# A change to a kernel

A Trainium2 kernel in Tile for eight cores. Each change is traced through the code before it is run; then its result is given, and at the end why.

## The inputs

From the reference program:

~~~python
D_MODEL = 1024
BATCH = 1
SEQ = 1024
DEPTH = 1
CHUNK = 64
N_MEM = 256
EPS = 1e-6
ROPE_THETA = 10000.0
NEG = -1e30
A_HEADS = 4
A_DK = 64
A_DV = 2 * A_DK
A_QK_W = A_HEADS * 2 * A_DK
A_WIDTH = A_HEADS * A_DV
Q_BLOCK = 128
B_HEADS = 8
B_DH = 64
B_WIDTH = B_HEADS * B_DH
B_LEFT_CHUNKS = 8
B_MAX_REL = 256
X_HEADS = 4
X_DH = D_MODEL // X_HEADS
D_FF = -(-(8 * D_MODEL) // (3 * 256)) * 256
OFF_QA = 0
OFF_KA = OFF_QA + A_QK_W
OFF_VA = OFF_KA + A_QK_W
OFF_QB = OFF_VA + A_WIDTH
OFF_KB = OFF_QB + B_WIDTH
OFF_VB = OFF_KB + B_WIDTH
OFF_GA = OFF_VB + B_WIDTH
OFF_GB = OFF_GA + D_MODEL
IN_COLS = OFF_GB + D_MODEL
kernel_name = "hybrid_diffattn_chunkband_memxattn_swiglu"
_drawn_inputs = setup_float32
def setup_float32(seed: int = 0) -> dict:
    key = jax.random.key(0)
    ks = jax.random.split(key, 24)
    nrm = lambda k, shape, sc: jax.random.normal(k, shape, jnp.float32) * sc
    gain = lambda k, shape: 1.0 + 0.05 * jax.random.normal(k, shape, jnp.float32)
    L = DEPTH
    return {
        "x": nrm(ks[0], (BATCH, SEQ, D_MODEL), 1.0),
        "mem": nrm(ks[1], (BATCH, N_MEM, D_MODEL), 1.0),
        "norm_mix_g": gain(ks[2], (L, D_MODEL)),
        "w_in": nrm(ks[3], (L, D_MODEL, IN_COLS), D_MODEL ** -0.5),
        "lam_q1": nrm(ks[4], (L, A_DK), 0.1),
        "lam_k1": nrm(ks[5], (L, A_DK), 0.1),
        "lam_q2": nrm(ks[6], (L, A_DK), 0.1),
        "lam_k2": nrm(ks[7], (L, A_DK), 0.1),
        "subln_g": gain(ks[8], (L, A_DV)),
        "rel_bias": nrm(ks[9], (L, B_HEADS, 2 * B_MAX_REL + 1), 0.1),
        "w_up_a": nrm(ks[10], (L, A_WIDTH, D_MODEL), A_WIDTH ** -0.5),
        "w_up_b": nrm(ks[11], (L, B_WIDTH, D_MODEL), B_WIDTH ** -0.5),
        "w_out": nrm(ks[12], (L, D_MODEL, D_MODEL), D_MODEL ** -0.5),
        "norm_cross_g": gain(ks[13], (L, D_MODEL)),
        "norm_mem_g": gain(ks[14], (L, D_MODEL)),
        "w_cq": nrm(ks[15], (L, D_MODEL, D_MODEL), D_MODEL ** -0.5),
        "w_ckv": nrm(ks[16], (L, D_MODEL, 2 * D_MODEL), D_MODEL ** -0.5),
        "w_co": nrm(ks[17], (L, D_MODEL, D_MODEL), D_MODEL ** -0.5),
        "norm_ffn_g": gain(ks[18], (L, D_MODEL)),
        "w_gate_up": nrm(ks[19], (L, D_MODEL, 2 * D_FF), D_MODEL ** -0.5),
        "w_down": nrm(ks[20], (L, D_FF, D_MODEL), D_FF ** -0.5),
        "norm_final_g": gain(ks[21], (D_MODEL,)),
    }
def setup_float32(seed=0):
    import zlib
    import numpy as np
    out = dict(_drawn_inputs(seed))
    spreads = {}
    factors = {'lam_k1': 4.019,
     'lam_q2': 4.261,
     'rel_bias': 8.0,
     'norm_cross_g': 8.0,
     'norm_mem_g': 7.287,
     'norm_ffn_g': 8.0}
    for name, (base, spread) in spreads.items():
        noise = np.random.default_rng([zlib.crc32(name.encode()), seed]).standard_normal(out[name].shape)
        drawn = base * np.exp(spread * noise) if base else spread * noise
        out[name] = __import__('jax').numpy.asarray(drawn.astype(out[name].dtype))
    for name, factor in factors.items():
        out[name] = (out[name] * factor).astype(out[name].dtype)
    return out
def setup_inputs():
    return {k: jnp.asarray(v).astype(jnp.bfloat16) for k, v in setup_float32(0).items()}
~~~

## The kernel

This version passes the check below.

~~~python
import numpy as np
import ml_dtypes
from concourse import mybir, bass
I32 = mybir.dt.int32
BF = mybir.dt.bfloat16
H = mybir.dt.float16
FR = mybir.dt.float32r
F32 = mybir.dt.float32
ACTF = mybir.ActivationFunctionType
ALU = mybir.AluOpType
AX = mybir.AxisListType
NEG = -1e30
EPS = 1e-6
LAM_INIT = 0.8 - 0.6
def input_shard_spec():
    return {"rel_bias": (None, ("core_a", "core_b", "hbm"), None)}
def _consts():
    eye = np.eye(128, dtype=np.float32)
    anti = eye[::-1].copy()
    mask = np.zeros((128, 128), np.float32)
    mask[:64, 64:] = NEG
    cm = np.concatenate([eye, anti, mask], axis=1).astype(ml_dtypes.bfloat16)
    inv = 1.0 / (10000.0 ** (np.arange(0, 64, 2, dtype=np.float32) / 64))
    ang = np.arange(1024, dtype=np.float32)[None, :] * inv[:, None]
    c, s = np.cos(ang), np.sin(ang)
    tab = np.stack([np.concatenate([c, c], 0), np.concatenate([s, -s], 0)], axis=1)
    return cm, np.ascontiguousarray(tab).astype(np.float16)
def kernel(tc, ins, outs):
    nc = tc.nc
    G8 = [list(range(8))]
    out = outs[0]
    x, mem, w_in = ins["x"], ins["mem"], ins["w_in"]
    cm_np, tab_np = _consts()
    cm_d = nc.inline_tensor(cm_np, name="cm_const")
    tab_d = nc.inline_tensor(tab_np, name="tab_const")
    def kp(w, n0=None, n1=None):
        a = w[0].rearrange("(k p) n -> p k n", p=128)
        return a if n0 is None else a[:, :, n0:n1]
    P = tc.tile_pool(name="P", bufs=1)
    pp = P.__enter__()
    PS = tc.tile_pool(name="PS", bufs=1, space=bass.MemoryType.PSUM)
    ps = PS.__enter__()
    def big():
        return ps.tile([128, 1024], F32, tag="big", bufs=3, name="big")
    def sm():
        return ps.tile([128, 512], F32, tag="sm", bufs=2, name="sm")
    def pst(dt):
        return ps.tile([128, 1024], dt, tag="sm", bufs=2, name="pst")
    def wtile(name, dt=BF):
        return pp.tile([128, 8, 1024], dt, tag="W", bufs=8, name=name)
    hT = wtile("hT")
    xall = wtile("xall")
    Win = wtile("Win")
    WinB, WinH = Win[:], Win[:].bitcast(H)
    W_qk, W_vv, W_kv = WinH[:, :, 0:256], WinH[:, :, 256:448], WinH[:, :, 704:960]
    W_ups, W_out, W_cq, W_co = (wtile(n) for n in ("W_ups", "W_out", "W_cq", "W_co"))
    CH = [(i * 512, min(512, 2816 - i * 512)) for i in range(6)]
    W_gu = {}
    Gr = pp.tile([128, 8, 256], H, name="Gr")
    yAr = pp.tile([128, 8, 128], H, name="yAr")
    yBr = pp.tile([128, 8, 64], H, name="yBr")
    KVr = pp.tile([128, 8, 512], H, name="KVr")
    rs_all = pp.tile([128, 8, 1], F32, name="rs_all")
    cm = pp.tile([128, 384], BF, name="cm")
    ident, anti, maskA = cm[:, 0:128], cm[:, 128:256], cm[:, 256:384]
    id16 = pp.tile([128, 128], H, name="id16")
    id2 = pp.tile([128, 128], BF, name="id2")
    id2h = pp.tile([128, 128], H, name="id2h")
    zero = pp.tile([128, 128], H, name="zero")
    ones = pp.tile([128, 128], H, name="ones")
    onec = pp.tile([128, 1], BF, name="onec")
    grow = pp.tile([32, 128], BF, name="grow")
    gf = pp.tile([128, 4, 8], F32, name="gf")
    gh = pp.tile([128, 8], F32, name="gh")
    xoT = pp.tile([128, 8, 128], BF, name="xoT")
    x1T = pp.tile([128, 8, 128], H, name="x1T")
    subg = pp.tile([128, 1], BF, name="subg")
    subf = pp.tile([128, 1], F32, name="subf")
    gfin = pp.tile([128, 1024], BF, name="gfin")
    lamt = pp.tile([128, 4, 64], BF, name="lamt")
    lam = pp.tile([128, 8], F32, name="lam")
    EN = mybir.EngineType
    MS = tc.manual_schedule(engines={EN.PE, EN.Activation, EN.DVE, EN.SP, EN.Pool})
    MS.__enter__()
    col = tc.collective(replica_groups=G8, shared_outs=[rs_all[:], Gr[:], yAr[:], yBr[:], KVr[:]], sems=5)
    cc = col.__enter__()
    EP = tc.tile_pool(name="E", bufs=1)
    ep = EP.__enter__()
    tab = ep.tile([64, 2, 1024], H, name="tab")
    rb = ep.tile([128, 1024], H, name="rb")
    x_own = ep.tile([128, 1024], BF, tag="xo", name="x_own")
    rs_own = ep.tile([128, 1], F32, name="rs_own")
    e1 = ep.tile([1, 768], BF, name="e1")
    TB = ep.tile([128, 640], BF, name="TB")
    QA = ep.tile([128, 1024], H, name="QA")
    KA = ep.tile([128, 1024], H, name="KA")
    QB = ep.tile([128, 1024], H, name="QB")
    KB = ep.tile([128, 1024], H, name="KB")
    NMA = ep.tile([128, 8, 65], H, name="NMA")
    NMB = ep.tile([128, 8], H, name="NMB")
    VV = ep.tile([128, 8, 194], H, name="VV")
    yB_s = ep.tile([128, 8, 64], H, name="yB_s")
    mraw = xall[:, 0:2, :]
    mT = xall[:, 2:4, :].rearrange("p a (b f) -> p (a b) f", f=256)
    rbm = ep.tile([128, 256], H, name="rbm")
    DR = tc.tile_pool(name="DR", bufs=1, space=bass.MemoryType.DRAM)
    dr = DR.__enter__()
    extd = dr.tile([1, 768], BF, name="extd")
    gated = dr.tile([8, 16], H, name="gated")
    gate32 = dr.tile([1, 1], F32, name="gate32")
    nc.scalar.dma_start(out=cm[:], in_=cm_d[:, :])
    pid_a = nc.scalar.partition_id()
    nc.scalar.dma_start(out=x_own[:], in_=x[0, bass.ds(pid_a * 128, 128), :])
    for i, n in enumerate(["norm_mix_g", "norm_mem_g", "norm_cross_g", "norm_ffn_g"]):
        nc.gpsimd.dma_start(out=grow[i * 8:(i + 1) * 8, :], in_=ins[n][0].rearrange("(k p) -> k p", p=128))
    nc.gpsimd.dma_start(out=e1[:, 0:384], in_=ins["rel_bias"][0, :, 129:513])
    nc.gpsimd.dma_start(out=tab[:], in_=tab_d[:, :, :])
    for t in range(3):
        nc.sync.dma_start(out=xall[:, t, :], in_=x[0, t * 128:(t + 1) * 128, :])
    pid = nc.sync.partition_id()
    nc.sync.dma_start(out=xall[:, 3, :], in_=x[0, 384:512, :])
    wi = w_in[0].rearrange("(k p) n -> p k n", p=128)
    for i, off in enumerate([0, 1536, 512, 2048]):
        nc.sync.dma_start(out=WinB[:, :, i * 64:(i + 1) * 64], in_=wi[:, :, bass.ds(pid * 64 + off, 64)])
    def load_w(W, n):
        for a in (0, 2, 4, 6):
            nc.sync.dma_start(out=W[:, a:a + 2, :], in_=kp(ins[n])[:, a:a + 2, :])
    def load_gu(j):
        o, n = CH[j]
        W_gu[j] = wtile(f"W_gu{j}").rearrange("p k (u n) -> p k u n", u=2)
        for u in range(2):
            for a in (0, 4):
                nc.sync.dma_start(out=W_gu[j][:, a:a + 4, u, 0:n], in_=kp(ins["w_gate_up"], u * 2816 + o, u * 2816 + o + n)[:, a:a + 4])
    epst = pp.tile([128, 2], F32, name="epst")
    nc.vector.memset(ones[:], 1.0)
    nc.vector.memset(onec[:], 1.0)
    nc.vector.memset(epst[:, 0:1], EPS)
    nc.vector.memset(epst[:, 1:2], 4 * EPS)
    nc.vector.memset(QA[:], 0.0)
    nc.vector.memset(KA[:], 0.0)
    nc.vector.memset(QB[:], 0.0)
    nc.vector.memset(KB[:], 0.0)
    nc.gpsimd.memset(KA[64:65, :], 1.0)
    nc.gpsimd.memset(KB[0:1, :], 1.0)
    nc.vector.memset(NMA[:], 0.0)
    nc.vector.memset(VV[:, :, 0:1], 1.0)
    nc.vector.memset(VV[:, :, 193:194], 1.0)
    nc.vector.tensor_copy(id16[:], ident)
    pool = {"s": ep}
    def rsqrt_(y, m, eps, n=1):
        w = pool["s"].tile([128, 3, n], F32, tag="nw", bufs=3, name="nw")
        wi_ = w[:].bitcast(I32)
        nc.vector.tensor_scalar(w[:, 0], m, 256.0 * eps, None, ALU.add)
        nc.vector.tensor_scalar(wi_[:, 1], wi_[:, 0], 1, None, ALU.logical_shift_right)
        nc.vector.tensor_scalar(wi_[:, 1], wi_[:, 1], -1.0, float(0x5F3759DF), ALU.mult, ALU.add)
        for c in (3.0, 12.0):
            dst = w[:, 1] if c == 3.0 else y
            if n == 1:
                nc.vector.scalar_tensor_tensor(w[:, 2], w[:, 1], w[:, 0], w[:, 1], ALU.mult, ALU.mult)
            else:
                nc.vector.tensor_tensor(w[:, 2], w[:, 1], w[:, 1], ALU.mult)
                nc.vector.tensor_tensor(w[:, 2], w[:, 2], w[:, 0], ALU.mult)
            nc.vector.scalar_tensor_tensor(dst, w[:, 2], c, w[:, 1], ALU.subtract, ALU.mult)
    def transp(src, dst, ev):
        p = pst(BF)
        for k in range(8):
            nc.tensor.transpose(p[:, k * 128:(k + 1) * 128], src[:, k * 128:(k + 1) * 128], ident)
        pr = p[:].rearrange("p (k f) -> p k f", k=8)
        if ev == "dve":
            nc.vector.tensor_copy(dst[:, :, :], pr)
        else:
            nc.scalar.copy(dst[:, :, :], pr)
    ms0 = ep.tile([128, 8], F32, name="ms0")
    nc.scalar.activation(ms0[:, 7:8], epst[:, 1:2], ACTF.Sqrt)
    pqk = {}
    dgs = ep.tile([128, 8, 128], H, tag="ys", name="dgs")
    def proj(half, blk):
        hs = slice(half * 512, half * 512 + 512)
        p = pqk[half, blk] = big()
        for k in range(8):
            nc.tensor.matmul(p[:, 0:512], W_qk[:, k, blk * 128:(blk + 1) * 128], hT[:, k, hs], start=(k == 0), stop=(k == 7))
    def warm(n):
        p = sm()
        for _ in range(n):
            nc.tensor.matmul(p[:], QA[:, 0:128], QA[:, 0:512], start=True, stop=True)
    warm(6)
    for t in range(3):
        transp(xall[:, t, :], hT[:, :, t * 128:(t + 1) * 128], "dve" if t == 1 else "act")
        if t == 2:
            pgf = sm()
            nc.tensor.matmul(pgf[:, 0:32], grow[:], ident[0:32, 0:32], start=True, stop=True)
            nc.vector.tensor_copy(gf[:].rearrange("p a k -> p (a k)"), pgf[:, 0:32])
            nc.vector.tensor_copy(e1[:, 384:768], e1[:, 383:384].to_broadcast([1, 384]))
            nc.vector.tensor_scalar(e1[:], e1[:], 8.0, None, ALU.mult)
    nc.scalar.activation(big()[:], x_own[:], ACTF.Square, scale=1.0 / 32, accum_out=ms0[:, 0:1])
    nc.scalar.activation(ms0[:, 1:2], ms0[:, 0:1], ACTF.Sqrt, bias=epst[:, 0:1])
    nc.vector.reciprocal(rs_own[:], ms0[:, 1:2])
    nc.scalar.activation(ms0[:, 6:7], epst[:, 1:2], ACTF.Exp)
    inc = cc.remote_dma_broadcast_einops(rs_all[:], rs_own[:], remote_sem=cc.sems[4], repeat="R p f -> S p R f")
    cc.wait_inc(cc.sems[4], inc, acquire=[rs_all[:]])
    nc.sync.dma_start(out=gate32[0:1, 0:1], in_=rs_own[0:1, :])
    for t in range(4, 8):
        nc.sync.dma_start(out=xall[:, t, :], in_=x[0, t * 128:(t + 1) * 128, :])
    nc.sync.dma_start(out=WinB[:, :, 256:384], in_=wi[:, :, bass.ds((pid // 2) * 128 + 1024, 128)])
    nc.sync.dma_start(out=WinB[:, :, 384:448], in_=wi[:, :, bass.ds(pid * 64 + 2560, 64)])
    nc.sync.dma_start(out=extd[:], in_=e1[:])
    wk = ins["w_ckv"][0].rearrange("(k p) n -> p k n", p=128)
    ea = extd[:]
    nc.sync.dma_start(out=TB[:], in_=bass.AP(tensor=ea.tensor, offset=ea.offset, ap=[[1, 128], [1, 640]]))
    nc.sync.dma_start(out=WinB[:, :, 448:576], in_=wi[:, :, bass.ds(pid * 128 + 3072, 128)])
    nc.sync.dma_start(out=WinB[:, :, 576:704], in_=wi[:, :, bass.ds(pid * 128 + 4096, 128)])
    for t in range(2):
        nc.sync.dma_start(out=mraw[:, t, :], in_=mem[0, t * 128:(t + 1) * 128, :])
    nc.sync.dma_start(out=WinB[:, :, 704:832], in_=wk[:, :, bass.ds(pid * 128, 128)])
    nc.sync.dma_start(out=WinB[:, :, 832:960], in_=wk[:, :, bass.ds(pid * 128 + 1024, 128)])
    for i, n in enumerate(["w_up_a", "w_up_b"]):
        for a in (0, 2):
            nc.sync.dma_start(out=W_ups[:, i * 4 + a:i * 4 + a + 2, :], in_=kp(ins[n])[:, a:a + 2, :])
    load_w(W_out, "w_out")
    load_w(W_cq, "w_cq")
    load_w(W_co, "w_co")
    load_gu(0)
    transp(xall[:, 3, :], hT[:, :, 384:512], "dve")
    for k in range(8):
        nc.vector.tensor_scalar(W_qk[:, k], WinB[:, k, 0:256], gf[:, 0, k:k + 1], None, ALU.mult)
    cosT, sinT = tab[:, 0], tab[:, 1]
    raw = {}
    def rcopy(half, blk):
        raw[half, blk] = ep.tile([128, 512], H, tag="raw", bufs=2, name="raw")
        nc.scalar.copy(raw[half, blk][:], pqk[half, blk][:, 0:512])
    def rope(half, blk):
        hs = slice(half * 512, half * 512 + 512)
        A, B = ((QA, QB), (KA, KB))[blk]
        p = raw[half, blk]
        if blk == 0:
            rbb = rb[0:64, hs].unsqueeze(1).to_broadcast([64, 2, 512])
            nc.vector.tensor_tensor(tab[:, :, hs], tab[:, :, hs], rbb, ALU.mult)
        r1 = ep.tile([64, 512], H, tag="r1", name="r1")
        r2 = ep.tile([64, 512], H, tag="r2", name="r2")
        nc.vector.tensor_tensor(r1[:], p[0:64, :], cosT[:, hs], ALU.mult)
        nc.vector.tensor_tensor(r2[0:32, :], p[32:64, :], sinT[32:64, hs], ALU.mult)
        nc.vector.tensor_tensor(r2[32:64, :], p[0:32, :], sinT[0:32, hs], ALU.mult)
        nc.vector.tensor_tensor(A[0:64, hs], r1[:], r2[:], ALU.add)
        nc.gpsimd.tensor_tensor(B[64:128, hs], p[64:128, :], rb[64:128, hs], ALU.mult)
    warm(5)
    proj(0, 0)
    rcopy(0, 0)
    for t in range(8):
        nc.vector.tensor_scalar(dgs[:, t], id16[:], rs_all[:, t], None, ALU.mult)
    transp(xall[:, 4, :], hT[:, :, 512:640], "act")
    transp(xall[:, 5, :], hT[:, :, 640:768], "dve")
    p = big()
    for hh in range(2):
        nc.tensor.matmul(p[:, hh * 512:(hh + 1) * 512], ones[:], dgs[:, hh * 4:hh * 4 + 4, :], start=True, stop=True)
    nc.scalar.copy(rb[:], p[:])
    transp(xall[:, 6, :], hT[:, :, 768:896], "act")
    transp(xall[:, 7, :], hT[:, :, 896:1024], "dve")
    proj(0, 1)
    yA_s = ep.tile([128, 8, 128], H, tag="ys", name="yA_s")
    rsm = ep.tile([128, 2], F32, name="rsm")
    dgm = ep.tile([128, 2, 128], H, name="dgm")
    def mem_stats():
        for t in range(2):
            nc.scalar.activation(xall[:, 5, :], mraw[:, t, :], ACTF.Square, scale=0.5, accum_out=ms0[:, t + 2:t + 3])
    def mem_rstd():
        rsqrt_(rsm[:], ms0[:, 2:4], EPS, 2)
        for t in range(2):
            nc.vector.tensor_scalar(dgm[:, t], id16[:], rsm[:, t:t + 1], None, ALU.mult)
    def vv_scale(ks):
        for k in ks:
            nc.scalar.activation(W_vv[:, k], WinB[:, k, 256:448], ACTF.Copy, scale=gf[:, 0, k:k + 1])
    rope(0, 0)
    rcopy(0, 1)
    vv_scale(range(0, 5))
    rope(0, 1)
    proj(1, 0)
    rcopy(1, 0)
    rope(1, 0)
    proj(1, 1)
    vv_scale(range(5, 8))
    rcopy(1, 1)
    nc.gpsimd.memset(zero[:], 0.0)
    nc.gpsimd.tensor_scalar(id2h[:], ident, 2.0, None, ALU.mult)
    nc.gpsimd.tensor_scalar(id2[:], ident, 2.0, None, ALU.mult)
    nc.gpsimd.tensor_scalar(gh[:], gf[:, 2, :], 0.5, None, ALU.mult)
    nc.gpsimd.dma_start(out=subg[:], in_=ins["subln_g"][0].rearrange("(p o) -> p o", o=1))
    for i, n in enumerate(["lam_q1", "lam_k1", "lam_q2", "lam_k2"]):
        nc.gpsimd.dma_start(out=lamt[:, i, :], in_=ins[n][0:1, :].to_broadcast([128, 64]))
    nc.gpsimd.dma_start(out=gfin[:], in_=ins["norm_final_g"].rearrange("(o d) -> o d", o=1).to_broadcast([128, 1024]))
    PTA = [ep.tile([128, 1024 - 128 * kt], H, name=f"PTA{kt}") for kt in range(8)]
    def pieces(lo, hi, step=512):
        c = lo
        while c < hi:
            n = min(hi, (c // step + 1) * step)
            yield c, n
            c = n
    def max_A(t):
        w = (t + 1) * 128
        p = big()
        for a, b in pieces(0, w):
            nc.tensor.matmul(p[:, a:b], QA[:, t * 128:(t + 1) * 128], KA[:, a:b], start=True, stop=(b != w))
        nc.tensor.matmul(p[:, w - 128:w], ident, maskA, start=False, stop=True)
        nc.vector.tensor_reduce(NMA[:, t, 64:65], p[:, 0:w], AX.X, ALU.max, negate=True)
    def max_B(t):
        k0 = max(0, t - 4)
        w = (t + 1 - k0) * 128
        p = big()
        for a, b in pieces(0, w):
            nc.tensor.matmul(p[:, a:b], QB[:, t * 128:(t + 1) * 128], KB[:, k0 * 128 + a:k0 * 128 + b], start=True, stop=False)
        for kt in range(k0, t + 1):
            d = t - kt
            o = (kt - k0) * 128
            nc.tensor.matmul(p[:, o:o + 128], TB[:, d * 128:(d + 1) * 128], anti, start=False, stop=(o + 128 == w or (o + 128) % 512 == 0))
        nc.vector.tensor_reduce(NMB[:, t:t + 1], p[:, 0:w], AX.X, ALU.max, negate=True)
    def v_proj(t):
        p = sm()
        for i in range(2):
            for k in range(8):
                nc.tensor.matmul(p[:, i * 192:i * 192 + 192], hT[:, k, (t + i) * 128:(t + i + 1) * 128], W_vv[:, k, :], start=(k == 0), stop=(k == 7))
        for i in range(2):
            nc.scalar.activation(VV[:, t + i, 1:193], p[:, i * 192:i * 192 + 192], ACTF.Copy, scale=rs_all[:, t + i])
    def aug_A(hq):
        p = sm()
        for i in range(4):
            t = hq * 4 + i
            nc.tensor.matmul(p[0:65, i * 128:(i + 1) * 128], NMA[:, t, :], ident, start=True, stop=True)
        nc.scalar.copy(QA[64:65, hq * 512:(hq + 1) * 512], p[64:65, :])
    def aug_B(hq):
        p = sm()
        for i in range(4):
            t = hq * 4 + i
            nc.tensor.matmul(p[0:1, i * 128:(i + 1) * 128], NMB[:, t:t + 1], ident, start=True, stop=True)
        nc.scalar.copy(QB[0:1, hq * 512:(hq + 1) * 512], p[0:1, :])
    def mem_T(t):
        transp(mraw[:, t, :], mT[:, :, t * 128:(t + 1) * 128], "act")
    def mem_rb():
        p = sm()
        nc.tensor.matmul(p[:, 0:256], ones[:], dgm[:], start=True, stop=True)
        nc.scalar.copy(rbm[:], p[:, 0:256])
    def mem_kv_mm():
        p = big()
        for k in range(8):
            nc.tensor.matmul(p[:, 0:256], W_kv[:, k, 0:128], mT[:, k, :], start=(k == 0), stop=(k == 7))
        p2 = big()
        for t in range(2):
            for k in range(8):
                nc.tensor.matmul(p2[:, t * 128:(t + 1) * 128], mT[:, k, t * 128:(t + 1) * 128], W_kv[:, k, 128:256], start=(k == 0), stop=(k == 7))
        return p, p2
    def mem_kv_ev(p, p2):
        KV_s = ep.tile([128, 512], H, tag="xo", name="KV_s")
        for t in range(2):
            nc.scalar.activation(KV_s[:, 256 + t * 128:384 + t * 128], p2[:, t * 128:(t + 1) * 128], ACTF.Copy, scale=rsm[:, t:t + 1])
        nc.vector.tensor_tensor(KV_s[:, 0:256], p[:, 0:256], rbm[:], ALU.mult)
        inc = cc.remote_dma_broadcast_einops(KVr[:], KV_s[:], remote_sem=cc.sems[3], repeat="R p f -> S p R f")
        cc.wait_inc(cc.sems[3], inc, acquire=[KVr[:]])
    max_A(0)
    max_A(1)
    rope(1, 1)
    v_proj(0)
    nc.vector.memset(TB[0:64, 0:64], NEG)
    nc.vector.memset(TB[64:128, 576:640], NEG)
    max_A(2)
    max_A(3)
    v_proj(2)
    max_A(4)
    v_proj(4)
    max_A(5)
    for k in range(8):
        nc.vector.tensor_scalar(WinH[:, k, 448:704], WinB[:, k, 448:704], gf[:, 0, k:k + 1], None, ALU.mult)
    v_proj(6)
    PTB = []
    def PTB_tiles():
        lo = ep.tile([128, 3, 640], H, name="PTB_lo")
        PTB.extend(lo[:, kt, :] for kt in range(3))
        PTB.extend(ep.tile([128, 128 * (min(kt + 4, 7) - kt + 1)], H, name=f"PTB{kt}") for kt in range(3, 8))
        G.append(ep.tile([128, 8, 256], H, name="G_s"))
    G = []
    def st_A(kt):
        w = 1024 - kt * 128
        p = big()
        for a, b in pieces(0, w):
            nc.tensor.matmul(p[:, a:b], KA[:, kt * 128:(kt + 1) * 128], QA[:, kt * 128 + a:kt * 128 + b], start=True, stop=(a != 0))
        nc.tensor.matmul(p[:, 0:128], maskA, ident, start=False, stop=True)
        nc.scalar.activation(PTA[kt][:, :], p[:, 0:w], ACTF.Exp, scale=0.125)
    def st_B(kt):
        w = 128 * (min(kt + 4, 7) - kt + 1)
        p = big()
        for a, b in pieces(0, w):
            nc.tensor.matmul(p[:, a:b], KB[:, kt * 128:(kt + 1) * 128], QB[:, kt * 128 + a:kt * 128 + b], start=True, stop=False)
            nc.tensor.matmul(p[:, a:b], anti, TB[:, a:b], start=False, stop=True)
        nc.scalar.activation(PTB[kt][:, :], p[:, 0:w], ACTF.Exp, scale=0.125)
    def g_mm(ab, hh):
        hs = slice(hh * 512, hh * 512 + 512)
        p = sm()
        for k in range(8):
            nc.tensor.matmul(p[:], WinH[:, k, 448 + ab * 128:576 + ab * 128], hT[:, k, hs], start=(k == 0), stop=(k == 7))
        return p, ab, hh
    def g_ev(p, ab, hh):
        hs = slice(hh * 512, hh * 512 + 512)
        gt = ep.tile([128, 512], H, tag="gt", bufs=1, name="gt")
        nc.vector.tensor_tensor(gt[:], p[:], rb[:, hs], ALU.mult)
        nc.scalar.activation(G[0][:, hh * 4:hh * 4 + 4, ab * 128:(ab + 1) * 128], gt[:].rearrange("p (s f) -> p s f", s=4), ACTF.Tanh, scale=0.5)
    rs = ep.tile([128, 16], F32, name="rs")
    def pv(ts, PT, y, lag, w, vo, lo):
        p = sm()
        v = p[:, 0:len(ts) * w].rearrange("p (t f) -> p t f", f=w)
        for i, t in enumerate(ts):
            k0 = max(0, t - lag)
            for kt in range(k0, t + 1):
                o = (t - kt) * 128
                nc.tensor.matmul(v[:, i, :], PT[kt][:, o:o + 128], VV[:, kt, vo:vo + w], start=(kt == k0), stop=(kt == t))
            yield
        n = len(ts)
        r = rs[:, ts[0] + (8 if lo else 0):ts[0] + n + (8 if lo else 0)]
        nc.vector.reciprocal(r, v[:, :, lo:lo + 1].rearrange("p t o -> p (t o)"))
        d = w - 1
        src = v[:, :, 0:d] if lo else v[:, :, 1:w]
        nc.vector.tensor_tensor(y[:, ts[0]:ts[0] + n, :], src, r.unsqueeze(2).to_broadcast([128, n, d]), ALU.mult)
        yield
    def pv_A(ts):
        return pv(ts, PTA, yA_s, 8, 129, 0, 0)
    def pv_B(ts):
        return pv(ts, PTB, yB_s, 4, 65, 129, 64)
    def run(g):
        for _ in g:
            pass
    PTB_tiles()
    def kv_scale(t):
        nc.scalar.activation(WinH[:, t, 704:960], WinB[:, t, 704:960], ACTF.Copy, scale=gf[:, 1, t:t + 1])
    max_A(6)
    max_A(7)
    aug_A(0)
    g0 = g_mm(0, 0)
    aug_A(1)
    g_ev(*g0)
    mem_T(0)
    g0 = g_mm(1, 0)
    for kt in range(8):
        st_A(kt)
        max_B(kt)
        kv_scale(kt)
        if kt == 2:
            mem_T(1)
        if kt == 4:
            transp(x_own, xoT, "act")
        if kt == 1:
            g_ev(*g0)
            g0 = g_mm(0, 1)
        if kt == 3:
            g_ev(*g0)
            g0 = g_mm(1, 1)
        if kt == 5:
            g_ev(*g0)
            inc = cc.remote_dma_broadcast_einops(Gr[:], G[0][:], remote_sem=cc.sems[0], rearrange="R p S f -> S p R f")
            cc.wait_inc(cc.sems[0], inc, acquire=[Gr[:]])
            aug_B(0)
    mem_stats()
    l2 = xall[:, 7, 0:256].bitcast(F32).rearrange("p (a f) -> p a f", a=2)
    nc.vector.tensor_tensor(l2[:, 0], lamt[:, 0], lamt[:, 1], ALU.mult)
    nc.vector.tensor_tensor(l2[:, 1], lamt[:, 2], lamt[:, 3], ALU.mult)
    nc.vector.tensor_reduce(lam[:, 0:2], l2, AX.X, ALU.add)
    run(pv_A([0, 1, 2]))
    aug_B(1)
    nc.scalar.activation(lam[:, 2:4], lam[:, 0:2], ACTF.Exp)
    st_B(0)
    mem_rstd()
    run(pv_A([3, 4, 5]))
    st_B(1)
    run(pv_A([6, 7]))
    inc = cc.remote_dma_broadcast_einops(yAr[:], yA_s[:], remote_sem=cc.sems[1], rearrange="R p S f -> S p R f")
    cc.wait_inc(cc.sems[1], inc, acquire=[yAr[:]])
    nc.vector.tensor_tensor(lam[:, 4:5], lam[:, 3:4], lam[:, 2:3], ALU.subtract)
    nc.vector.tensor_scalar(lam[:, 5:6], lam[:, 4:5], -LAM_INIT, None, ALU.add)
    nc.vector.tensor_scalar(subf[:], subg[:], 1.0 - LAM_INIT, None, ALU.mult)
    st_B(2)
    pb0 = pv_B([0, 1, 2, 3])
    next(pb0)
    next(pb0)
    st_B(3)
    next(pb0)
    st_B(4)
    run(pb0)
    pb1 = pv_B([4, 5, 6, 7])
    st_B(5)
    next(pb1)
    st_B(6)
    next(pb1)
    st_B(7)
    next(pb1)
    o32 = xall[:, 4, 0:512].bitcast(H).rearrange("p (h f) -> p h f", h=4)
    osq = xall[:, 5, :].bitcast(F32).rearrange("p (h f) -> p h f", h=4)
    dgo = xall[:, 6, 0:512].bitcast(H).rearrange("p (h f) -> p h f", h=4)
    wtmp = ep.tile([128, 12], F32, name="wtmp")
    yv = yAr[:].rearrange("p (h c) f -> p h c f", c=2)
    nc.vector.scalar_tensor_tensor(o32, yv[:, :, 1], lam[:, 5:6], yv[:, :, 0], ALU.mult, ALU.add)
    for h in range(4):
        nc.scalar.activation(osq[:, h], o32[:, h], ACTF.Square, scale=2.0 ** 0.5, accum_out=wtmp[:, 4 + h:5 + h])
    run(pb1)
    inc = cc.remote_dma_broadcast_einops(yBr[:], yB_s[:], remote_sem=cc.sems[2], rearrange="R p S f -> S p R f")
    cc.wait_inc(cc.sems[2], inc, acquire=[yBr[:]])
    nc.sync.dma_start(out=gated[0:1, :], in_=yBr[0:1, 0, 0:16])
    load_gu(1)
    rsqrt_(wtmp[:, 8:12], wtmp[:, 4:8], EPS, 4)
    for h in range(4):
        nc.vector.tensor_scalar(dgo[:, h], id16[:], wtmp[:, 8 + h:9 + h], None, ALU.mult)
    mem_rb()
    kvp = mem_kv_mm()
    pto = sm()
    for h in range(4):
        nc.tensor.matmul(pto[:, h * 128:(h + 1) * 128], o32[:, h, :], dgo[:, h], start=True, stop=True)
    mem_kv_ev(*kvp)
    load_gu(2)
    load_gu(3)
    DR.__exit__(None, None, None)
    EP.__exit__(None, None, None)
    col.__exit__(None, None, None)
    LP = tc.tile_pool(name="L", bufs=1, reuse_waits="tile")
    lp = LP.__enter__()
    pool["s"] = lp
    every = lp.tile([128, 8, 1024], BF, name="every")
    rs_ev = lp.tile([128, 8, 1], F32, name="rs_ev")
    W_dn = []
    wd = ins["w_down"][0].rearrange("(k p) n -> p k n", p=128)
    def load_dn():
        a = len(W_dn)
        b = min(a + 8, 22)
        w = wtile("W_dn")
        m = (a + b) // 2
        for c, d in ((a, m), (m, b)):
            nc.sync.dma_start(out=w[:, c - a:d - a, :], in_=wd[:, c:d, :])
        W_dn.extend(w[:, i, :] for i in range(b - a))
    def v3(ap, k=4):
        return ap.rearrange("p (k f) -> p k f", k=k)
    mgT = lp.tile([128, 8, 128], H, tag="s4", name="mgT")
    m1 = lp.tile([128, 8, 128], H, tag="s5", name="m1")
    m2 = lp.tile([128, 8, 128], H, tag="s6", name="m2")
    yT = lp.tile([128, 8, 128], H, tag="s3", name="yT")
    nc.scalar.activation(yT[:, 0:4, :], v3(pto[:]), ACTF.Copy, scale=subf[:])
    def up(s_, p, cs):
        for i, c in enumerate(cs):
            for k in range(4):
                nc.tensor.matmul(p[:, i * 128:(i + 1) * 128], W_ups[:, s_ * 4 + k, c * 128:(c + 1) * 128], yT[:, s_ * 4 + k, :], start=(k == 0), stop=(k == 3))
        n = len(cs)
        sl = slice(cs[0], cs[0] + n)
        mo = (m1, m2)[s_]
        nc.vector.scalar_tensor_tensor(mo[:, sl], Gr[:, sl, s_ * 128:(s_ + 1) * 128], 1.0, v3(p[:, 0:n * 128], n), ALU.add, ALU.mult)
        if s_ == 1:
            nc.vector.tensor_tensor(mgT[:, sl], m1[:, sl], m2[:, sl], ALU.add)
    pt = pst(H)
    ybf = yBr[:].rearrange("p r f -> p (r f)")
    for h in range(4):
        nc.tensor.transpose(pt[:, h * 128:(h + 1) * 128], ybf[:, h * 128:(h + 1) * 128], id16[:])
    nc.scalar.copy(yT[:, 4:8, :], v3(pt[:, 0:512]))
    up(0, big()[:, 0:512], range(0, 4))
    up(0, big()[:, 0:512], range(4, 8))
    up(1, big()[:, 0:512], range(0, 4))
    up(1, sm()[:, :], range(4, 6))
    up(1, sm()[:, :], range(6, 8))
    load_gu(4)
    st = lp.tile([128, 16], F32, name="st")
    def resid0(idm, baseT, hh):
        p = big()[:, 0:512]
        nc.tensor.matmul(p, idm, baseT[:, hh * 4:hh * 4 + 4, :], start=True, stop=False)
        return p
    def resid1(p, W, actT, hh, ks):
        for c in range(4):
            for k in ks:
                cb = hh * 4 + c
                nc.tensor.matmul(p[:, c * 128:(c + 1) * 128], W[:, k, cb * 128:(cb + 1) * 128], actT[:, k, :], start=False, stop=(k == 7 and c == 3))
    def after(p, hh, gain, sqs, cps, xg, sq, xT):
        nc.vector.tensor_tensor(xg[:, hh * 4:hh * 4 + 4], v3(p), gain[:, hh * 4:hh * 4 + 4].unsqueeze(2).to_broadcast([128, 4, 128]), ALU.mult)
        nc.scalar.activation(sq[:, hh * 4:hh * 4 + 4], v3(p), ACTF.Square, scale=sqs)
        nc.scalar.activation(xT[:, hh * 4:hh * 4 + 4], v3(p), ACTF.Copy, scale=cps)
    def stats(sq, y):
        p = big()
        for k in range(8):
            nc.tensor.matmul(p[:, 0:1], sq[:, k, :], onec[:], start=(k == 0), stop=(k == 7))
        rsqrt_(y, p[:, 0:1], EPS)
    xg = lp.tile([128, 8, 128], H, tag="s7", name="xg")
    sq = lp.tile([128, 8, 128], BF, tag="s8", name="sq")
    pr = [resid0(id2[:], xoT, hh) for hh in range(2)]
    for hh, ks in ((0, range(0, 4)), (1, range(0, 4)), (0, range(4, 8)), (1, range(4, 8))):
        resid1(pr[hh], W_out, mgT, hh, ks)
    for hh, p in enumerate(pr):
        after(p, hh, gh, 0.25, 0.5, xg, sq, x1T)
    load_gu(5)
    qT = lp.tile([128, 8, 128], H, tag="s3", name="qT")
    pc = lp.tile([128, 4, 256], H, tag="s0", name="pc")
    pT = lp.tile([128, 8, 128], H, tag="s1", name="pT")
    oT = lp.tile([128, 8, 128], H, tag="s5", name="oT")
    cmx = lp.tile([128, 20], F32, name="cmx")
    rc = st[:, 0:1]
    def cq(p, cs, ks):
        for c in cs:
            for k in ks:
                o = (c % 4) * 128
                nc.tensor.matmul(p[:, o:o + 128], W_cq[:, k, c * 128:(c + 1) * 128], xg[:, k, :], start=False, stop=(k == 7 and c % 4 == 3))
    def zstart(p):
        nc.tensor.matmul(p, zero[:], W_cq[:, 0, 0:512], start=True, stop=False)
    def score(g):
        s = big()
        for i in range(2):
            h = g * 2 + i
            for c2 in range(2):
                nc.tensor.matmul(s[:, i * 256:i * 256 + 256], qT[:, h * 2 + c2, :], KVr[:, h * 2 + c2, 0:256], start=(c2 == 0), stop=(c2 == 1))
        return s
    def smax(g, s):
        b = g * 10
        mx, mb, ls, rl = (cmx[:, b + 2 * i:b + 2 * i + 2] for i in range(4))
        nc.vector.tensor_reduce(mx, s[:, 0:512].rearrange("p (i f) -> p i f", i=2), AX.X, ALU.max, negate=True)
        nc.vector.tensor_scalar(mb, mx, st[:, 1:2], None, ALU.mult)
        for i in range(2):
            nc.scalar.activation(pc[:, g * 2 + i, :], s[:, i * 256:i * 256 + 256], ACTF.Exp, bias=mb[:, i:i + 1], scale=st[:, 1:2], accum_out=ls[:, i:i + 1])
        nc.vector.reciprocal(rl, ls)
        ds = []
        for i in range(2):
            d = lp.tile([128, 128], H, tag="dgh", bufs=4, name="dgh")
            nc.vector.tensor_scalar(d[:], id16[:], rl[:, i:i + 1], None, ALU.mult)
            ds.append(d)
        return ds
    def att_T(g, ds):
        pt = big()
        for i in range(2):
            for m in range(2):
                o = (i * 2 + m) * 128
                nc.tensor.matmul(pt[:, o:o + 128], pc[:, g * 2 + i, m * 128:(m + 1) * 128], ds[i][:], start=True, stop=True)
        nc.scalar.copy(pT[:, g * 4:g * 4 + 4, :], v3(pt[:, 0:512]))
    def att_V(g):
        po = sm()
        for i in range(2):
            h = g * 2 + i
            for c2 in range(2):
                o = (i * 2 + c2) * 128
                for m in range(2):
                    nc.tensor.matmul(po[:, o:o + 128], KVr[:, h * 2 + c2, 256 + m * 128:384 + m * 128], pT[:, h * 2 + m, :], start=(m == 0), stop=(m == 1))
        nc.vector.tensor_copy(oT[:, g * 4:g * 4 + 4, :], v3(po[:]))
    qp = sm(), sm()
    zstart(qp[0][:])
    cq(qp[0], range(0, 4), range(0, 4))
    zstart(qp[1][:])
    cq(qp[0], range(0, 4), range(4, 8))
    nc.scalar.copy(qT[:, 0:4, :], v3(qp[0][:]))
    stats(sq, rc)
    nc.vector.tensor_scalar(st[:, 1:2], rc, 1.0 / 16, None, ALU.mult)
    cq(qp[1], [4, 5], range(8))
    s0 = score(0)
    cq(qp[1], [6, 7], range(8))
    nc.vector.tensor_copy(qT[:, 4:8, :], v3(qp[1][:]))
    d0 = smax(0, s0)
    s1 = score(1)
    att_T(0, d0)
    d1 = smax(1, s1)
    att_V(0)
    pr = [resid0(id16[:], x1T, 0)]
    att_T(1, d1)
    resid1(pr[0], W_co, oT, 0, range(0, 4))
    att_V(1)
    pr.append(resid0(id16[:], x1T, 1))
    resid1(pr[1], W_co, oT, 1, range(0, 4))
    load_dn()
    x2T = lp.tile([128, 8, 128], H, name="x2T")
    xf = lp.tile([128, 8, 128], H, tag="s4", name="xf")
    sq2 = lp.tile([128, 8, 128], BF, tag="s8", name="sq2")
    resid1(pr[0], W_co, oT, 0, range(4, 8))
    resid1(pr[1], W_co, oT, 1, range(4, 8))
    for hh, p in enumerate(pr):
        after(p, hh, gf[:, 3], 0.5, 1.0, xf, sq2, x2T)
    load_dn()
    aT = lp.tile([128, 22, 128], BF, name="aT")
    rbf = lp.tile([128, 128], F32, name="rbf")
    dgf = lp.tile([128, 128], H, name="dgf")
    for j in range(6):
        o, n = CH[j]
        nb = n // 128
        pgu = big()
        pgu = pgu[:, 0:512], pgu[:, 512:1024]
        for u, p in enumerate(pgu):
            if j == 0:
                nc.tensor.matmul(p, zero[:], W_gu[0][:, 0, u, 0:512], start=True, stop=False)
                for k in range(4):
                    for cb in range(4):
                        nc.tensor.matmul(p[:, cb * 128:(cb + 1) * 128], W_gu[0][:, k, u, cb * 128:(cb + 1) * 128], xf[:, k, :], start=False, stop=False)
                if u == 1:
                    stats(sq2, st[:, 2:3])
                    nc.vector.tensor_scalar(dgf[:], id16[:], st[:, 2:3], None, ALU.mult)
                continue
            for cb in range(nb):
                for k in range(8):
                    nc.tensor.matmul(p[:, cb * 128:(cb + 1) * 128], W_gu[j][:, k, u, cb * 128:(cb + 1) * 128], xf[:, k, :], start=(k == 0), stop=(k == 7))
        if j == 0:
            for u, p in enumerate(pgu):
                for k in range(4, 8):
                    for cb in range(4):
                        nc.tensor.matmul(p[:, cb * 128:(cb + 1) * 128], W_gu[0][:, k, u, cb * 128:(cb + 1) * 128], xf[:, k, :], start=False, stop=(k == 7 and cb == 3))
            pb_ = sm()
            nc.tensor.matmul(pb_[:, 0:128], ones[:], dgf[:], start=True, stop=True)
            nc.scalar.copy(rbf[:], pb_[:, 0:128])
        pg, pu = (v3(p[:, 0:n], nb) for p in pgu)
        if j == 0:
            load_dn()
        rbb = rbf[:].unsqueeze(1).to_broadcast([128, nb, 128])
        gs = lp.tile([128, 4, 128], H, tag="gs", bufs=2, name="gs")
        ur = lp.tile([128, 4, 128], BF, tag="ur", bufs=2, name="ur")
        th = lp.tile([128, 4, 128], H, tag="th", bufs=2, name="th")
        sg = lp.tile([128, 4, 128], BF, tag="sg", bufs=2, name="sg")
        nc.vector.tensor_tensor(gs[:, 0:nb], pg, rbb, ALU.mult)
        nc.scalar.activation(th[:, 0:nb], gs[:, 0:nb], ACTF.Tanh, scale=0.5)
        nc.vector.tensor_tensor(ur[:, 0:nb], pu, rbb, ALU.mult)
        nc.vector.scalar_tensor_tensor(sg[:, 0:nb], th[:, 0:nb], 1.0, gs[:, 0:nb], ALU.add, ALU.mult)
        nc.vector.tensor_tensor(aT[:, j * 4:j * 4 + nb], sg[:, 0:nb], ur[:, 0:nb], ALU.mult)
    nc.scalar.activation(st[:, 8:9], epst[:, 1:2], ACTF.Sqrt)
    ms3 = lp.tile([128, 5], F32, name="ms3")
    jk = lp.tile([128, 512], BF, tag="s3", name="jk")
    t0 = lp.tile([128, 512], F32, tag="s4", name="t0")
    yo = lp.tile([128, 1024], BF, tag="s5", name="yo")
    p3 = []
    for hh in range(2):
        cs = slice(hh * 512, hh * 512 + 512)
        p = big()
        p3.append(p)
        for k in range(22):
            nc.tensor.matmul(p[:, 0:512], aT[:, k, :], W_dn[k][:, cs], start=(k == 0), stop=(k == 21))
            if k == 8:
                for c in range(4):
                    nc.tensor.matmul(p[:, c * 128:(c + 1) * 128], x2T[:, hh * 4 + c, :], id2h[:], start=False, stop=False)
        nc.scalar.activation(jk[:], p[:, 0:512], ACTF.Square, scale=1.0 / 64, accum_out=ms3[:, hh:hh + 1])
        if hh == 0:
            nc.vector.tensor_scalar(ms3[:, 2:3], ms3[:, 0:1], 4.0, 4 * EPS, ALU.mult, ALU.add)
            nc.vector.tensor_tensor(t0[:], p[:, 0:512], gfin[:, 0:512], ALU.mult)
    nc.scalar.activation(ms3[:, 3:4], ms3[:, 1:2], ACTF.Sqrt, scale=4.0, bias=ms3[:, 2:3])
    nc.vector.reciprocal(ms3[:, 4:5], ms3[:, 3:4])
    nc.scalar.activation(yo[:, 0:512], t0[:], ACTF.Copy, scale=ms3[:, 4:5])
    nc.vector.scalar_tensor_tensor(yo[:, 512:1024], p3[1][:, 0:512], ms3[:, 4:5], gfin[:, 512:1024], ALU.mult, ALU.mult)
    with tc.collective(replica_groups=G8, shared_outs=[every[:]], sems=1) as c2:
        inc = c2.remote_dma_broadcast_einops(every[:], yo[:], remote_sem=c2.sems[0], repeat="R p f -> S p R f")
        c2.wait_inc(c2.sems[0], inc, acquire=[every[:]])
    nc.sync.dma_start(out=out[0].rearrange("(r p) f -> p r f", r=8), in_=every[:])
    MS.__exit__(None, None, None)
    LP.__exit__(None, None, None)
    PS.__exit__(None, None, None)
    P.__exit__(None, None, None)
~~~

## The check

Each version is built for the chip and then run in the instruction-level simulator with its race detector on. The run must end, and the outputs must be finite and agree with the reference within bounds. A version can fail by a data race, a semaphore race, a deadlock, NaN or inf, wrong values, a read of memory that it has not written, or a refusal by the build. The simulator fills memory that was never written with NaN and refuses most reads of bytes that still belong to an earlier tile. Tile gives a tile its slot at its first write; tiles of one tag take their slots in the order in which the code first writes them, while other ready work may be reordered; a deadlock over slots is found when the kernel is built.

## Change 1, to the kernel above

~~~diff
--- before.py
+++ after.py
@@ -1,6 +1,7 @@
 import numpy as np
 import ml_dtypes
 from concourse import mybir, bass
+from concourse.libnrt import PhysicalAddress, logical_to_physical_core_id, get_dma_mask_from_physical
 I32 = mybir.dt.int32
 BF = mybir.dt.bfloat16
 H = mybir.dt.float16
@@ -14,6 +15,11 @@
 LAM_INIT = 0.8 - 0.6
 def input_shard_spec():
     return {"rel_bias": (None, ("core_a", "core_b", "hbm"), None)}
+def _route(arm, src, dst):
+    base = arm.logical - arm.logical % 8
+    ps, pd = (logical_to_physical_core_id(base + r, 0) for r in (src, dst))
+    pa = PhysicalAddress.from_phys(pd, node_id=arm.pa.node_id)
+    return pa.rid, pa.pnc, get_dma_mask_from_physical(ps, pd)
 def _consts():
     eye = np.eye(128, dtype=np.float32)
     anti = eye[::-1].copy()
@@ -454,7 +460,6 @@
             inc = cc.remote_dma_broadcast_einops(Gr[:], G[0][:], remote_sem=cc.sems[0], rearrange="R p S f -> S p R f")
             cc.wait_inc(cc.sems[0], inc, acquire=[Gr[:]])
             aug_B(0)
-    mem_stats()
     l2 = xall[:, 7, 0:256].bitcast(F32).rearrange("p (a f) -> p a f", a=2)
     nc.vector.tensor_tensor(l2[:, 0], lamt[:, 0], lamt[:, 1], ALU.mult)
     nc.vector.tensor_tensor(l2[:, 1], lamt[:, 2], lamt[:, 3], ALU.mult)
@@ -463,9 +468,9 @@
     aug_B(1)
     nc.scalar.activation(lam[:, 2:4], lam[:, 0:2], ACTF.Exp)
     st_B(0)
-    mem_rstd()
     run(pv_A([3, 4, 5]))
     st_B(1)
+    mem_stats()
     run(pv_A([6, 7]))
     inc = cc.remote_dma_broadcast_einops(yAr[:], yA_s[:], remote_sem=cc.sems[1], rearrange="R p S f -> S p R f")
     cc.wait_inc(cc.sems[1], inc, acquire=[yAr[:]])
@@ -473,6 +478,7 @@
     nc.vector.tensor_scalar(lam[:, 5:6], lam[:, 4:5], -LAM_INIT, None, ALU.add)
     nc.vector.tensor_scalar(subf[:], subg[:], 1.0 - LAM_INIT, None, ALU.mult)
     st_B(2)
+    mem_rstd()
     pb0 = pv_B([0, 1, 2, 3])
     next(pb0)
     next(pb0)
@@ -732,9 +738,14 @@
     nc.scalar.activation(yo[:, 0:512], t0[:], ACTF.Copy, scale=ms3[:, 4:5])
     nc.vector.scalar_tensor_tensor(yo[:, 512:1024], p3[1][:, 0:512], ms3[:, 4:5], gfin[:, 512:1024], ALU.mult, ALU.mult)
     with tc.collective(replica_groups=G8, shared_outs=[every[:]], sems=1) as c2:
-        inc = c2.remote_dma_broadcast_einops(every[:], yo[:], remote_sem=c2.sems[0], repeat="R p f -> S p R f")
-        c2.wait_inc(c2.sems[0], inc, acquire=[every[:]])
-    nc.sync.dma_start(out=out[0].rearrange("(r p) f -> p r f", r=8), in_=every[:])
+        (recv,) = c2.sems
+        for arm in tc.SwitchCoreId([EN.Pool, EN.SP], n=128):
+            me = arm.logical % 8
+            rid, pnc, mask = _route(arm, me, 0)
+            c2.remote_dma_fused([bass.RemoteDMATransfer(srcs=[bass.Src(yo[:])], dsts=[bass.Dst(every[:, me, :], rid=rid, pnc=pnc, write_sem=recv.sem)], dma_engine_mask=mask)])
+            if me == 0:
+                c2.wait_inc(recv, sum(bin(_route(arm, r, 0)[2]).count("1") for r in range(8)), acquire=[every[:]])
+                nc.sync.dma_start(out=out[0].rearrange("(r p) f -> p r f", r=8), in_=every[:])
     MS.__exit__(None, None, None)
     LP.__exit__(None, None, None)
     PS.__exit__(None, None, None)
~~~

### Trace

1. The hunks, in order:
 - Imports: three names from `concourse.libnrt`. No buffer.
 - `_route(arm, src, dst)`: pure Python that gives `rid`, `pnc` and a DMA mask. No buffer.
 - `mem_stats()` leaves the spot before `l2`. It reads `mraw` (`xall[:, 0:2]`) and writes scratch `xall[:, 5]` and `ms0[:, 2:4]`.
 - `mem_rstd()` leaves the spot after `st_B(0)`, and `mem_stats()` is put after `st_B(1)`. `mem_rstd` touches tag `nw` (bufs 3), `rsm` and `dgm`.
 - `mem_rstd()` is put after `st_B(2)`.
 - The tail: the broadcast of `yo` into `every` on all cores becomes one send per core to core 0. Only core 0 waits and stores `out`. It touches `c2.sems[0]`, `every` `[128, 8, 1024]` and `out`.

2. `mem_stats` at its new place. Is `mraw` still intact? `xall[:, 0:2]` is loaded from `mem` by `nc.sync.dma_start(out=mraw[:, t, :], ...)` and read by `mem_T`. Later writers to `xall` are `l2` in index 7, `o32` in 4, `osq` in 5 and `dgo` in 6. None touches 0 or 1. The views `mT` occupy 2 and 3. The bytes stand when the Square reads them.

3. Does the scratch `xall[:, 5, :]` clash with another user? Token tile 5 was transposed long before by `transp(xall[:, 5, :], hT[:, :, 640:768], "dve")`. The next user is `osq = xall[:, 5, :].bitcast(F32)`, written by ACT after `st_B(7)`. The `mem_stats` Squares come before it on ACT, in both code and queue order, and nothing reads their scratch result. Tile orders overlapping writes through its access history, so this closes.

4. Who reads `ms0[:, 2:4]`, and is it written first? `rsqrt_(rsm[:], ms0[:, 2:4], EPS, 2)` sits in `mem_rstd`, now after `st_B(2)`. `mem_stats` sits after `st_B(1)`, so both columns are written before the read under the same name. Columns 0, 1, 6 and 7 belong to other users. Accumulator t=0 fills column 2 and t=1 fills column 3.

5. Who reads `rsm` and `dgm`? `mem_rb` takes `dgm`, and `mem_kv_ev` takes `rsm[:, t:t + 1]`. Both are called after `run(pb1)` and after the second `rsqrt_`. The new place is still ahead of them. No read comes before its write.

6. Can the new order make a cycle? ACT now runs: Exp of `st_B(1)`, two Squares, then Exp of `st_B(2)`. The Squares wait on the `mem` loads, issued on SP early. DVE runs the `pv_A([6, 7])` normalisation, the three `lam`/`subf` ops, then `mem_rstd`, which waits on the Squares. The Squares wait on no DVE result of that stretch. The PE work of `st_B(2)` needs a `big` slot, freed by an earlier Exp. No edge goes back.

7. Slots of `nw`: the only calls with `pool["s"] = ep` are `mem_rstd` (n=2) and the one on `wtmp` (n=4). Two tiles in three slots, in the same first-write order as before. The `W` slots: `W_gu3` takes the slot of `xall`, and `load_gu(3)` follows every read of `xall`, the moved ones included. Closed.

8. Does `lam` still have its data? `l2` at `xall[:, 7, 0:256]` is untouched by the move. `st_B(0)` no longer has `mem_rstd` behind it on DVE, so `pv_A([3,4,5])` just starts sooner.

9. The tail, addressing. On core r, `me = arm.logical % 8` is r. For r=0 the destination is `every[:, 0, :]`, for r=3 `every[:, 3, :]`, for r=7 `every[:, 7, :]`. Each is `[128, 1024]` BF, the shape of `yo`. All eight indices are covered once, with no overlap. The store uses `out[0].rearrange("(r p) f -> p r f", r=8)`, so slice r lands in rows 128r to 128r+127. Those are the rows that `x_own` took with `pid_a * 128`. The values agree with the old layout.

10. The route. `base` is the first logical core of the group of eight. `src` and `dst` are mapped to physical ids, and the mask comes from `get_dma_mask_from_physical(ps, pd)`. For the sender r the mask is `_route(arm, r, 0)[2]`; core 0 calls the same function with the same arguments for its sum. Could the sender and the receiver differ? Both use `base` of the same group and destination 0, so the sets match.

11. The count. `c2.wait_inc(recv, sum(... .count("1") for r in range(8)), ...)` expects one increment per masked engine per sender. The Trainium skill, on DMA, says each participating engine's last descriptor posts a strongly ordered +1, landing after that engine's data. With m engines in a mask a send gives m increments, if the unseen `remote_dma_fused` posts one per masked engine. The total is reached only once all eight sends are complete, so no partial set can satisfy the wait. The same skill page warns that two DMAs sharing one semaphore can satisfy an intermediate count early. Here the single wait is for the full total of all eight, so that warning does not bite.

12. Can a second increment or a clear meet that semaphore? `c2` asks for `sems=1`, and it has one use on core 0. Cores 1 to 7 get no increments from other cores on their own copy, and their arms hold no `wait_inc`. Nothing is left pending on them. Closed on the printed lines.

13. May core 7 write core 0's `every` while core 0 still uses those bytes for an earlier tile? `every` is still in `shared_outs=[every[:]]` of the collective, whose entry declares the buffer on every core before sends. The handshake itself is in the builder and is not printed.

14. Is `yo` complete? `yo[:, 0:512]` is written by ACT and `yo[:, 512:1024]` by DVE, both before the send that reads `yo[:]`. Tile makes the sender wait for both. The source is not rewritten afterwards.

15. The engines of the switch: `tc.SwitchCoreId([EN.Pool, EN.SP], n=128)`. The remote send and the wait need a queue among these, and `nc.sync.dma_start` is SP. The store stands under `me == 0` after the wait with `acquire=[every[:]]`, so the read of `every` follows all eight arrivals. All arms of other cores hold only the send, so no core waits for a peer that skips its part.

16. What of `out` on cores 1 to 7? It is no longer written there. Whether the check compares those copies is not in the printed lines. If they were compared, unwritten memory would show NaN. A result gathered on core 0 is enough if the output is read from that core; this remains the main open risk.

17. Weighing: the moved statistics close on their readers. The tail covers all eight slices and waits for the full sum. The riskiest new access is core 0's read of `every`, closed by the `wait_inc` with its sum over eight masks and its `acquire`. Remaining doubts are the unwritten `out` on other cores and the unseen details of `remote_dma_fused`. The forecast is a pass.

Verdict before the run: it passes the check (chance of passing: 72 in 100).

### Result

The version passed the check.

## Why change 1 passed

A near version read memory that it had not written, or went out of bounds:

~~~text
concourse.bass_interp.WorkerFailure: Worker process crashed during simulation: 5 (exit code 1), 6 (exit code 1)
Worker 5 raised RuntimeError: Attempt to read data for sbuf tensor every_1022 (id: 96) accessed memory that's potentially conflicting with
- tab_137 (line 95, id: 35)
- rb_138 (line 96, id: 36)
- x_own_139 (line 97, id: 37)
- rs_own_140 (line 98, 
~~~

From that version to this one:

~~~diff
--- before.py
+++ after.py
@@ -740,5 +740,5 @@
     with tc.collective(replica_groups=G8, shared_outs=[every[:]], sems=1) as c2:
         (recv,) = c2.sems
-        for arm in tc.SwitchCoreId([EN.Pool], n=128):
+        for arm in tc.SwitchCoreId([EN.Pool, EN.SP], n=128):
             me = arm.logical % 8
             rid, pnc, mask = _route(arm, me, 0)
@@ -746,5 +746,5 @@
             if me == 0:
                 c2.wait_inc(recv, sum(bin(_route(arm, r, 0)[2]).count("1") for r in range(8)), acquire=[every[:]])
-    nc.sync.dma_start(out=out[0].rearrange("(r p) f -> p r f", r=8), in_=every[:])
+                nc.sync.dma_start(out=out[0].rearrange("(r p) f -> p r f", r=8), in_=every[:])
     MS.__exit__(None, None, None)
     LP.__exit__(None, None, None)
~~~

The easiest place to break is the read of `every`, now filled on core 0 only. Cores 1 to 7 only send, so their own `every` still overlays bytes of earlier tiles. The line that keeps it right is the store standing inside `if me == 0:`, after `c2.wait_inc(recv, ...)`, in a switch whose engine list includes `EN.SP`, the queue that issues the store.

In the near version the same `nc.sync.dma_start(out=out[0]...)` stood after the switch, so every core ran it. Its message shows workers 5 and 6 crashing, and worker 5 reading `every_1022` while its bytes might still belong to `tab`, `rb`, `x_own` and `rs_own`: early tiles of pool `E`, closed before pool `L`. Those cores had received nothing there.

On core 0 the store is a later read of a buffer in `acquire=`, and a dependent inside an arm waits for that arm's own count. The wait itself executes nothing; it is this read that waits for the sum over all eight masks. Each `every[:, me, :]` is a distinct slice, so all eight are filled.

The moved statistics also hold: `mem_stats()` precedes `mem_rstd()`, which precedes `mem_rb()` and `mem_kv_ev`, and `xall[:, 5, :]` is reused as `osq` only later.

On a chip. No chip run of this version is shown, and a pass in the simulator leaves that open.

The trace in hindsight. The forecast was right. Step 15 decided it by placing the store "under `me == 0` after the wait with `acquire=[every[:]]`", though it never said what other cores' copies of `every` hold. Its words "The remote send and the wait need a queue among these" are loose for the wait: `wait_inc` by default executes nothing and itself holds no queue; the store waits. Step 6's "freed by an earlier Exp" is false: counted in code order over three `big` slots, `st_B(2)` takes the slot of `max_B(7)`, which its `tensor_reduce` on DVE frees; that reduce comes before `aug_B(1)` and `st_B(0)`, so there is still no cycle. Step 7's "Two tiles in three slots" is right for `ep`, the pool it names; the later calls in `stats` use `lp`. Steps 11 and 13 rested on the unprinted `remote_dma_fused` and collective entry; the result settles both for the simulator. Step 16's doubt about unwritten `out` is settled likewise.

To carry over. When an all-core broadcast becomes a gather onto one core, check that every read of the gathered buffer moves into that core's arm with the wait, and that the switch covers the queue issuing it.
